# A change to a kernel

A Trainium2 kernel in Tile. Each change is traced through the code before it is run; then its result is given, and at the end why.

## The inputs

From the reference program:

~~~python
D_MODEL = 1024
BATCH = 1
SEQ = 1024
DEPTH = 1
DEC_BATCH = 8
DEC_SEQ = 16
PAST_LEN = 128
CHUNK = 64
MIX_WIDTH = D_MODEL
HEAD_DIM = 64
RWKV_WIDTH = MIX_WIDTH // 2
RWKV_HEADS = RWKV_WIDTH // HEAD_DIM
ATT_WIDTH = MIX_WIDTH - RWKV_WIDTH
ATT_HEADS = ATT_WIDTH // HEAD_DIM
DECAY_LORA = 64
ICLR_LORA = 64
GATE_LORA = 128
RWKV_COLS = 3 * RWKV_WIDTH + DECAY_LORA + ICLR_LORA + GATE_LORA
RWKV_SPLITS = [RWKV_WIDTH, 2 * RWKV_WIDTH, 3 * RWKV_WIDTH,
               3 * RWKV_WIDTH + DECAY_LORA, 3 * RWKV_WIDTH + DECAY_LORA + ICLR_LORA]
ATT_COLS = 3 * ATT_WIDTH
IN_COLS = RWKV_COLS + ATT_COLS
LEFT_CHUNKS = 8
ATT_WINDOW = LEFT_CHUNKS * CHUNK
BAND = ATT_WINDOW + CHUNK
REL_MAX = 128
N_REL = 2 * REL_MAX + 1
D_FF = 2816
NORM_EPS = 1e-5
GN_EPS = 64e-5
NEG_INF = -1e30
kernel_name = "rwkv7_chunkband_hymba_macaron_step"
_first_inputs = setup_inputs
_narrow_inputs = setup_inputs
~~~

## The kernel

This version passes the check below. Parts that the changes do not touch are left out, as marked.

~~~python
import math
from contextlib import ExitStack
import concourse.bass as bass
import concourse.tile as tile
from concourse import mybir
from concourse.masks import make_identity
from concourse._compat import with_exitstack
F32 = mybir.dt.float32
F32R = mybir.dt.float32r
AF = mybir.ActivationFunctionType
ALU = mybir.AluOpType
AX = mybir.AxisListType
PSUM = bass.MemoryType.PSUM
P = 128
DM = 1024
KC = DM // P
NPT = 8
NT = 9
T = NT * P
TG = 384
DFF = 2816
NF = DFF // P
NB, NQ = 8, 16
HD = 64
NPAIR = 4
NH = 2 * NPAIR
NRC = 14
L = 32
NG = 5
NCK = 8 * NG
SPAN = 1 + 1024 + NB * (NQ + 1)
DECAY = math.exp(-0.5)
NEG = -1e30
# ... lines 34 to 37 left out
def _flat(t):
    return t.rearrange("p c l -> p (c l)")
PARTS = ((0, 320), (640, 256))
HEAD_ORDER = (0, 2, 4, 6, 1, 3, 5, 7)
HEADS = (slice(0, HD), slice(HD, P))
QK = [(p, kind) for p in range(NPAIR) for kind in range(2)]
NQK = 8
def _bank(k, name):
    return k.psum.tile([P, 512], F32, tag=k.ptag, name=name)
def _constants(k, a):
    nc = k.nc
    c = k.const
    def t(shape, name):
        return c.tile(shape, F32, tag=name, name=name)
    k.ident = t([P, P], "ident")
    make_identity(nc, k.ident)
    k.mhalf = t([P, 8], "mhalf")
    nc.gpsimd.memset(k.mhalf, -0.5)
    k.vec = t([P, V_N], "vec")
def _vectors(k, parts, queue):
    nc = k.nc
    r, n = parts[0][0], sum(x[1] for x in parts)
    rows = k.h.tile([n, P], F32, tag="vrows", bufs=1, name="vrows")
    for r0, m, ap in parts:
        queue.dma_start(rows[r0 - r:r0 - r + m, :], ap.rearrange("(c p) -> c p", p=P))
    ps = _bank(k, "ps_v")
    nc.tensor.transpose(ps[:, :n], rows, k.ident[:n, :n])
    nc.vector.tensor_copy(k.vec[:, r:r + n], ps[:, :n])
def _more_vectors(k, a):
    nc = k.nc
    def t(shape, name):
        return k.const.tile(shape, F32, tag=name, name=name)
# ... lines 70 to 80 left out
def _bias_tables(k, a):
    nc = k.nc
    _more_vectors(k, a)
    yield
    room = k.xgp.tile([P, KC * TG], F32, tag="xg", bufs=6, name="room")
    tab = room[:8, 0:257]
    nc.scalar.dma_start(tab, a["rel_bias"][0])
    ext = room[:8, 384:768]
    nc.gpsimd.memset(ext, 0.0)
    nc.vector.tensor_scalar(ext[:, 127:384], tab, tab[:, 0:1], None, ALU.subtract)
    extd = k.tc.dram_tile([8, 384], F32, name="ext_d")
    nc.scalar.dma_start(extd, ext)
    k.maskb = room[:, 768:768 + P].rearrange("p (b q) -> p b q", q=NQ)
    nc.gpsimd.memset(k.maskb, 0.0)
    for step, base in ((-1, 0), (1, NQ - 1)):
        nc.gpsimd.affine_select(
            out=k.maskb, in_=k.maskb, pattern=[[step * NQ, NB], [0, NQ]], compare_op=ALU.is_ge,
            fill=NEG, base=base, channel_multiplier=-step)
    for p in range(NPAIR):
        yield
        buf = k.xgp.tile([P, KC * TG], F32, tag="xg", bufs=6, name="bias")
        rows = buf[:, 0:768]
        near = buf[:, 768:1280].rearrange("p (h c) -> p h c", h=2)
        samp = buf[:, 1280:1792].rearrange("p (h c) -> p h c", h=2)
        new = buf[:, 1792:1792 + 288].rearrange("p (h c) -> p h c", h=2)
        nc.scalar.dma_start(
            rows, extd[2 * p:2 * p + 2].rearrange("h c -> (h c)")[None, :].to_broadcast([P, 768]))
        sk = k.tc.dram_tile([P, 768], F32, name=f"skew{p}")
        nc.scalar.dma_start(sk, rows)
        nc.scalar.dma_start(near, bass.AP(sk.tensor, sk.offset + 127, [[767, P], [384, 2], [1, 256]]))
        for b in range(NB):
            nc.scalar.dma_start(new[b * NQ:(b + 1) * NQ],
                                bass.AP(sk.tensor, sk.offset + 127, [[767, NQ], [384, 2], [1, 144]]))
        nc.vector.memset(near[0:64, :, 192:256], NEG)
        for h in range(2):
            nc.vector.tensor_copy(samp[:, h, 0:P], new[:, h, 0:P])
            nc.vector.tensor_tensor(
                samp[:, h, P:].rearrange("p (b q) -> p b q", q=NQ),
                new[:, h, None, P:P + NQ].to_broadcast([P, NB, NQ]), k.maskb, ALU.add)
        k.bias[p] = k.tc.dram_tile([P, 4, 256], F32, name=f"bias{p}")
        nc.scalar.dma_start(k.bias[p].rearrange("p h c -> p (h c)"), buf[:, 768:1792])
def _split(k, dst, raw):
    k.nc.scalar.activation(dst[:, 0], raw, AF.Copy)
    k.nc.gpsimd.tensor_tensor(dst[:, 1], raw, dst[:, 0].bitcast(F32), ALU.subtract)
def _load_w(k, src, shape, rearr, **kw):
    raw = k.w.tile([P] + shape, F32, tag="raw", bufs=k.nraw, name="raw")
    k.wq.dma_start(raw, src.rearrange(rearr, **kw) if rearr else src)
    pool, nspl = k.spl
    d = pool.tile([P, 2] + shape, F32R, tag="spl", bufs=nspl, name="spl")
    _split(k, d, raw)
    return d
def _cols(k, w, f0):
    return _load_w(k, w[:, f0:f0 + P], [KC, P], "(c p) f -> p c f", p=P)
def _rms(k, x, junk):
    nc = k.nc
    ss = k.sm.tile([P, 1], F32, tag="ss", name="ss")
    rs = k.sm.tile([P, 1], F32, tag="rs", name="rs")
    nc.scalar.activation(junk, x, AF.Square, accum_out=ss)
    nc.vector.tensor_scalar(rs, ss, 1.0 / DM, 1e-5, ALU.mult, ALU.add)
    nc.gpsimd.tensor_tensor(ss, rs, k.mhalf[:, 0:1], ALU.pow)
    return ss
def _xg_tile(k):
    return k.xgp.tile([P, KC, TG], F32R, tag="xg", bufs=6, name="xg")
def _norm_t(k, v0, rooms):
    nc = k.nc
    for g in range(3):
        xns = []
        for i in range(3 * g, 3 * g + 3):
            xn = next(rooms)
            rs = _rms(k, k.x[i], xn)
            nc.vector.tensor_scalar(xn, k.x[i], rs, None, ALU.mult)
            xns.append(xn)
        hi, lo = _xg_tile(k), _xg_tile(k)
        for c in range(KC):
            ps = k.psum.tile([P, 512], F32, tag="g", name="ps_n")
            for j in range(3):
                nc.tensor.transpose(ps[:, j * P:(j + 1) * P], xns[j][:, c * P:(c + 1) * P], k.ident)
            gain = k.vec[:, v0 + c:v0 + c + 1]
            nc.scalar.activation(hi[:, c], ps[:, :TG], AF.Copy, scale=gain)
            nc.vector.scalar_tensor_tensor(
                lo[:, c], ps[:, :TG], gain, hi[:, c].bitcast(F32), ALU.mult, ALU.subtract)
        k.xg.append((hi, lo))
        yield
def _mm_cols(k, ps, w, g):
    while len(k.xg) <= g:
        next(k.norm)
    hi, lo = k.xg[g]
    mm = k.nc.tensor.matmul
    for c in range(KC):
        mm(ps, w[:, 0, c], hi[:, c], start=c == 0, stop=False)
        mm(ps, w[:, 0, c], lo[:, c], start=False, stop=False)
        mm(ps, w[:, 1, c], hi[:, c], start=False, stop=c == KC - 1)
def _x_forms(k, part, xns):
    nc = k.nc
    o, n = PARTS[part]
    F = k.F[part]
    def turned(c, half):
        ps = _bank(k, "ps_n")
        t = o + half * n
        end = t + n
        while t < end:
            i, r = divmod(t, P)
            m = min(P - r, end - t)
            at = t - o - half * n
            nc.tensor.transpose(ps[:, at:at + m], xns[i - o // P][r:r + m, c * P:c * P + P],
                                k.ident[r:r + m, r:r + m])
            t += m
        return ps[:, :n]
    for c in range(4):
        buf = k.bsp.tile([P, k.bsw], F32, tag=k.bst, bufs=k.nbs, name="bs")
        bs = buf[:, :4 * n].rearrange("p (j n) -> p j n", n=n)
        x11, x12, x21, x22 = [turned(cc, half) for cc, half in ((c, 0), (c, 1), (c + 4, 0), (c + 4, 1))]
        for j, ps in enumerate((x11, x21, x22)):
            nc.scalar.activation(F[:, 0, j, c], ps, AF.Copy)
            nc.vector.tensor_tensor(F[:, 1, j, c], ps, F[:, 0, j, c].bitcast(F32), ALU.subtract)
        sub = lambda out, x, y: nc.vector.tensor_tensor(bs[:, out], x, y, ALU.subtract)
        nc.scalar.activation(bs[:, 2], x12, AF.Copy)
        sub(0, bs[:, 2], x11)
        sub(1, x22, bs[:, 0])
        sub(2, x22, bs[:, 2])
        sub(3, x21, bs[:, 1])
        nc.scalar.activation(F[:, 0, 3:7, c], bs, AF.Copy)
        nc.gpsimd.tensor_tensor(F[:, 1, 3:7, c], bs, F[:, 0, 3:7, c].bitcast(F32), ALU.subtract)
def _w_forms(k, src):
    nc = k.nc
    raw = k.w.tile([P, KC, 2 * P], F32, tag="raw", bufs=2, name="raw")
    nc.sync.dma_start(raw, src.rearrange("(c p) f -> p c f", p=P))
    a11, a12 = raw[:, 0:4, 0:P], raw[:, 4:8, 0:P]
    a21, a22 = raw[:, 0:4, P:2 * P], raw[:, 4:8, P:2 * P]
    def form(x):
        d = k.w.tile([P, 2, 4, P], F32R, tag="frm", bufs=7, name="frm")
        nc.scalar.activation(d[:, 0], x, AF.Copy)
        nc.gpsimd.tensor_tensor(d[:, 1], x, d[:, 0].bitcast(F32), ALU.subtract)
        return d
    def comb(x, y, op):
        d = k.w.tile([P, 4, P], F32, tag="cmb", bufs=3, name="cmb")
        nc.vector.tensor_tensor(d, x, y, op)
        return d
    yield form(a11), 0, "a"
    s1 = comb(a21, a22, ALU.add)
    yield form(s1), 3, "c"
    s2 = comb(s1, a11, ALU.subtract)
    yield form(s2), 4, "a"
    yield form(a12), 1, "b"
    yield form(comb(a11, a21, ALU.subtract)), 5, "a"
    yield form(comb(a12, s2, ALU.subtract)), 2, "c"
    yield form(a22), 6, "a"
def _gate_up(k, wg, wu, hd, m, begun=None):
    nc = k.nc
    hs = [k.hx.tile([P, 2, 2, n], F32, tag=f"hs{p}", bufs=1, name="hs") for p, (o, n) in enumerate(PARTS)]
    for up, w in enumerate((wg, wu)):
        forms = begun if begun and not up else list(_w_forms(k, w[:, 2 * m * P:2 * m * P + 2 * P]))
        state = [{}, {}]
        turns = [(t, p) for t in range(7) for p in range(2)]
        if m == 0 or (up and m == NF // 2 - 1):
            turns = [(t, p) for p in range(2) for t in range(7)]
        for t, p in turns:
            frm, j, bank = forms[t]
            n = PARTS[p][1]
            st = state[p]
            new = bank not in st
            if new:
                ps = k.psum.tile([P, 512], F32, tag="a" if bank == "a" else "bc", bufs=4, name="pa" if bank == "a" else "pb")
                st[bank] = ps[:, :n]
            ps = st[bank]
            F = k.F[p]
            for c in range(4):
                kw = dict(skip_group_check=True)
                nc.tensor.matmul(ps, frm[:, 0, c], F[:, 0, j, c], start=new and c == 0, stop=False, **kw)
                nc.tensor.matmul(ps, frm[:, 0, c], F[:, 1, j, c], start=False, stop=False, **kw)
                nc.tensor.matmul(ps, frm[:, 1, c], F[:, 0, j, c], start=False, stop=c == 3, **kw)
            scale = 0.5 if up else 1.0
            def keep(name):
                r = k.w.tile([P, 320], F32, tag="r", bufs=4, name="r")[:, :n]
                nc.scalar.activation(r, ps, AF.Copy, scale=scale)
                st[name] = r
            def whole(r, f, half):
                h = hs[p][:, f, half]
                y = k.hx.tile([P, k.ny], F32, tag="y", bufs=2, name="y")[:, :n]
                nc.vector.scalar_tensor_tensor(y, ps, scale, st[r], ALU.mult, ALU.add)
                if up:
                    nc.gpsimd.tensor_tensor(h, h, y, ALU.mult)
                else:
                    nc.scalar.activation(h, y, AF.Silu)
            if t == 0:
                keep("m1")
            elif t == 1:
                keep("m5")
            elif t == 2:
                keep("u2")
            elif t == 3:
                whole("m1", 0, 0)
            elif t == 4:
                whole("m5", 1, 1)
            elif t == 5:
                whole("u2", 0, 1)
            else:
                h = hs[p][:, 1, 0]
                if up:
                    nc.vector.scalar_tensor_tensor(h, ps, scale, h, ALU.mult, ALU.mult)
                    o = PARTS[p][0]
                    (nc.scalar if m == NF // 2 - 1 else nc.sync).dma_start(hd[m][:, :, o:o + 2 * n], hs[p].rearrange("p f h n -> p f (h n)"))
                else:
                    nc.scalar.activation(h, ps, AF.Silu)
def _gain(k, src, pool, tag):
    gain = pool.tile([P, DM], F32, tag=tag, bufs=1, name="gain")
    k.nc.scalar.dma_start(gain, src[None, :].to_broadcast([P, DM]))
    return gain
def _gate_up_pool(k, s, pool):
    k.hx = pool(s, "hx")
    k.w = pool(s, "wa")
    k.psum, k.ptag = pool(s, "psum_a", space=PSUM, bufs=4), "a"
def _down_w(k, wd, f, pool, n):
    raw = k.w.tile([P, DM], F32, tag="raw", bufs=k.nraw, name="raw")
    k.nc.sync.dma_start(raw, wd[f * P:(f + 1) * P, :])
    d = pool.tile([P, 2, DM], F32R, tag="spl", bufs=n, name="spl")
    _split(k, d, raw)
    return d
def _down(k, s, pool, wd, hd, xd, done, beside=(), then=None):
    nc = k.nc
    mm = nc.tensor.matmul
    beside = iter(beside)
    w2 = pool(s, "wb")
    k.h = pool(s, "hb")
    k.xp = pool(s, "xb")
    k.psum, k.ptag = pool(s, "psum_b", space=PSUM, bufs=8), "g"
    for m in range(NF // 2):
        raw = k.h.tile([P, 2, T], F32, tag="hr", bufs=1, name="hr")
        nc.sync.dma_start(raw, hd[m])
        h = k.h.tile([P, 2, 2, T], F32R, tag="h", bufs=2, name="h")
        for f in range(2):
            nc.scalar.activation(h[:, 0, f], raw[:, f], AF.Copy)
            nc.gpsimd.tensor_tensor(h[:, 1, f], raw[:, f], h[:, 0, f].bitcast(F32), ALU.subtract)
        d = [_down_w(k, wd, 2 * m, k.w, 3), _down_w(k, wd, 2 * m + 1, w2, 2)]
        if m == 0:
            k.x = [k.xp.tile([P, DM], F32, tag=f"x{i}", name="x") for i in range(NT)]
            for i in range(NT):
                nc.sync.dma_start(k.x[i], xd[i])
        if m:
            next(beside, None)
        if m == NF // 2 - 1 and then is not None:
            then()
        for i in range(NT):
            a = slice(i * P, (i + 1) * P)
            for n in range(2):
                b = slice(512 * n, 512 * n + 512)
                ps = k.psum.tile([P, 512], F32, tag="g", name="pd")
                for f in range(2):
                    mm(ps, h[:, 0, f, a], d[f][:, 0, b], start=f == 0, stop=False)
                    mm(ps, h[:, 0, f, a], d[f][:, 1, b], start=False, stop=False)
                    mm(ps, h[:, 1, f, a], d[f][:, 0, b], start=False, stop=f == 1)
                xs = k.x[i][:, b]
                nc.vector.tensor_tensor(xs, ps, xs, ALU.add)
            if m == NF // 2 - 1:
                done(i)
def _shift_mix(k, out, cur, prev, c):
    nc = k.nc
    nc.scalar.activation(out, prev, AF.Copy, scale=k.vec[:, V_MU + c:V_MU + c + 1])
    nc.vector.scalar_tensor_tensor(out, cur, k.omu[:, c:c + 1], out, ALU.mult, ALU.add)
def _sample_view(t):
    return t[:, 1025:SPAN].rearrange("p (b l) -> p b l", l=NQ + 1)
def _project(k, a):
# ... lines 343 to 346 left out
    k.kso = io.tile([P, NH, HD], F32, tag="kso", bufs=1, name="kso")
    st = pr.tile([NB * NRC, P], F32, tag="st", bufs=1, name="st")
    nc.scalar.dma_start(st, a["state_shift"][0].rearrange("b (c p) -> (b c) p", p=P))
    ps = k.psum.tile([P, 512], F32, tag="g", name="ps_st")
    nc.tensor.transpose(ps[:, :NB * NRC], st, k.ident[:NB * NRC, :NB * NRC])
    stt = pr.tile([P, NB, NRC], F32, tag="stt", bufs=1, name="stt")
    nc.vector.tensor_copy(stt.rearrange("p b c -> p (b c)"), ps[:, :NB * NRC])
    last = pr.tile([P, NB + 1, NRC], F32, tag="last", bufs=1, name="last")
    def shifted(c):
        wt = k.first.pop(0) if k.first else _cols(k, w, c * P)
        pt = pr.tile([P, SPAN], F32, tag="pt", bufs=4, name="pt")
# ... lines 358 to 360 left out
        for g in range(3):
            ps = k.psum.tile([P, 512], F32, tag="g", name="ps_p")
# ... lines 363 to 372 left out
    def low(c, **kw):
        pt = shifted(c)
        sv = _sample_view(pt)
        m = pr.tile([P, T], F32, name="low", **kw)
        _shift_mix(k, m[:, :1024], pt[:, 1:1025], pt[:, 0:1024], c)
        ms = m[:, 1024:].rearrange("p (b l) -> p b l", l=NQ)
        _shift_mix(k, ms, sv[:, :, 1:], sv[:, :, :NQ], c)
        return m
    wa = low(12, tag="low", bufs=2)
# ... lines 382 to 385 left out
    k.begun, k.scaled = [], []
# ... lines 387 to 398 left out
    ps = k.psum.tile([P, 512], F32, tag="g", name="ps_l")
    nl = (NB + 1) * NRC
    nc.tensor.transpose(ps[:nl, :P], last.rearrange("p b c -> p (b c)"), k.ident)
    lt = pr.tile([nl, P], F32, tag="st", bufs=1, name="lt")
# ... lines 403 to 405 left out
def _attention_inputs(k, a):
# ... lines 407 to 415 left out
    for half in range(2):
        cols = slice(v0 + 256 * half, v0 + 256 * half + 256)
        wv = [_load_w(k, w[4 * P * j:4 * P * (j + 1), cols], [4, 256], "(c p) f -> p c f", p=P) for j in range(2)]
        for i in range(NT):
            hi, lo = k.xg[i // 3]
            s = slice((i % 3) * P, (i % 3) * P + P)
            ps = k.psum.tile([P, 512], F32, tag="g", name="ps_av")
# ... lines 423 to 427 left out
            t = io.tile([P, 4, HD], F32, tag="ev", bufs=4, name="vt")
# ... lines 429 to 436 left out
def _caches_out(k, name, t, heads=slice(0, NH)):
    for b in range(NB):
        k.aq.dma_start(k.o[name][0, b, heads].rearrange("h t d -> t h d"), t[b * NQ:(b + 1) * NQ])
def _attention_in(k, w, p, kind):
# ... lines 441 to 443 left out
    def tile(dt, name):
        return k.io.tile([P, TG], dt, tag="ev", bufs=4, name=name)
    d = k.tc.dram_tile([2, 2, HD, T], F32, name=f"qk{kind}{p}")
    (k.kd if kind else k.qd)[p] = d
    for g in range(3):
        s = slice(g * TG, g * TG + TG)
        ps = k.psum.tile([P, 512], F32, tag="g", name="ps_qk")
        _mm_cols(k, ps[:, :TG], wt, g)
        hi, lo = tile(F32R, "qkh"), tile(F32R, "qkl")
# ... lines 453 to 458 left out
        raw = tile(F32, "qk")
# ... lines 460 to 464 left out
        tiles = (4, 5) if g == 1 else (6, 7, 8)
        tp = k.psum.tile([P, 512], F32, tag="g", name="ps_ko")
# ... lines 467 to 476 left out
def _prepare_constants(k, a):
    nc = k.nc
    def t(shape, name):
        return k.pr.tile(shape, F32, tag=name, bufs=1, name=name)
# ... lines 481 to 508 left out
def _rwkv_prepare(k, p, low, pr, pk, pv):
    for g in range(NG):
        q = _prepare_tokens(k, p, g, low, pr, pk, pv)
        _prepare_more(k)
        k.begun.append(q)
def _prepare_more(k):
    if k.scaled:
        _prepare_products(k, k.scaled.pop(0))
    if k.begun:
        _prepare_chunks(k, k.begun[0])
        k.scaled.append(k.begun.pop(0))
def _prep_bank(k, name):
    return k.psr.tile([P, 512], F32, tag="r", bufs=3, name=name)
def _prepare_tokens(k, p, g, low, pr, pk, pv):
# ... lines 523 to 532 left out
    def tmp(name, l=ln):
        return k.pr.tile([P, 8, l], F32, tag="t", bufs=k.nt, name=name)
# ... lines 535 to 548 left out
    ps = _prep_bank(k, "ps_wa")
# ... lines 550 to 566 left out
    q.ps = _prep_bank(k, "ps_k")
    for j in range(nt):
        mm(q.ps[:, 256 + 2 * j:258 + 2 * j], _flat(q.kk)[:, j * P:(j + 1) * P], k.bones2, start=True, stop=True)
    q.rn = k.pr.tile([P, 4], F32, tag="rn", bufs=2, name="rn")
# ... lines 571 to 573 left out
def _prepare_chunks(k, q):
# ... lines 575 to 581 left out
    def col(r0):
        return k.vec[:, r0 + p:r0 + p + 1]
    def unit(name):
        return k.pr.tile([P, 8, 2 * L], F32, tag="u", bufs=k.nu, name=name)
    rnb = k.pr.tile([P, 4, HD], F32, tag="t", bufs=k.nt, name="rnb")
# ... lines 587 to 604 left out
def _prepare_products(k, q):
# ... lines 606 to 612 left out
    def col(r0):
        return k.vec[:, r0 + p:r0 + p + 1]
    def unit(name):
        return k.pr.tile([P, 8, 2 * L], F32, tag="u", bufs=k.nu, name=name)
    ps = _prep_bank(k, "ps_g")
# ... lines 618 to 628 left out
    ps = _prep_bank(k, "ps_t")
# ... lines 630 to 634 left out
    ps = _prep_bank(k, "ps_vt")
    for j in range(2):
        nc.tensor.transpose(ps[:, j * P:(j + 1) * P], _flat(q.v)[:, j * P:(j + 1) * P], k.ident)
    vt = k.pr.tile([P, 2, P], F32, tag="vtok", bufs=2, name="vtok")
    nc.scalar.activation(_flat(vt), ps[:, :256], AF.Copy)
    k.dq.dma_start(k.vmd[g][:, :, cs], vt)
    ps = _prep_bank(k, "ps_gl")
    t0 = 256 * g
    pg, pb = ps[:, 0:n], ps[:, 256:256 + n].rearrange("p (c l) -> p c l", l=ln)
    mm(pg, k.gw[:, cs], k.gate[:, t0:t0 + n], start=True, stop=True)
    mm(pb, k.bones, r, start=True, stop=True)
    gb = k.pr.tile([P, 2, 8 * L], F32, tag="u", bufs=k.nu, name="gb")
# ... lines 647 to 652 left out
def _invert(k, *parts):
    nc = k.nc
    am = k.iv.tile([P, L, L], F32, tag="inv_a", bufs=k.niv, name="inv_a")
    w = k.iv.tile([P, L, L], F32, tag="inv_w", bufs=k.niv, name="inv_w")
# ... lines 657 to 663 left out
    for s in range(L - 1):
        r, m = s + 1, L - 1 - s
        u = k.iv.tile([P, r, m], F32, tag="inv_t", bufs=2, name="inv_t")
# ... lines 667 to 671 left out
def _chunk_constants(k, a):
    nc = k.nc
    def t(shape, name):
        return k.rw.tile(shape, F32, tag=name, bufs=1, name=name)
    k.wst = [t([P, NPAIR, 2, 2, P], f"wst{i}") for i in range(2)]
    for w in k.wst:
        nc.vector.tensor_copy(w[0:HD].rearrange("r p e i (h d) -> r (p e i h) d", d=HD),
                              k.ident[0:HD, None, 0:HD].to_broadcast([HD, 4 * NH, HD]))
def _rwkv_load(k, i):
# ... lines 681 to 685 left out
    if j == 0:
        k.tt = rw.tile([P, 2, 8, L], F32, tag="tt", bufs=2, name="tt")
        nc.sync.dma_start(k.tt.rearrange("s a c t -> s (a c t)"), k.inv[:, :, g].rearrange("b s x t -> (b s) (x t)"))
    q.tt = k.tt[:, :, cj]
    q.mov = rw.tile([P, 4, NH, HD], F32, tag="mov", bufs=2, name="mov")
    nc.sync.dma_start(q.mov[HD:HD + L].rearrange("r c h d -> r c (h d)"),
                      k.vmd[g][:, j].rearrange("(c r) x -> r c x", r=L))
    q.wout = rw.tile([P, NH, 4, 2 * L], F32, tag="wout", bufs=2, name="wout")
# ... lines 694 to 701 left out
    q.gb = rw.tile([P, NPAIR, 2, n], F32, tag="gb", bufs=2, name="gb")
    nc.sync.dma_start(q.gb.rearrange("p b g t -> p (b g) t"), k.gb[:, :, :, t0:t0 + n].rearrange("p b g t -> p (b g) t"))
    return q
def _post_bank(k, name):
    return k.psc.tile([P, 512], F32, tag="p", bufs=1, name=name)
def _sample_states(k, a, j, mov):
    nc = k.nc
    for p in range(NPAIR):
        sin = k.rw.tile([P, 4, HD], F32, tag="sin", bufs=4, name="sin")
        nc.sync.dma_start(sin, a["state_wkv"][0, 4 * j:4 * j + 4, 2 * p:2 * p + 2].rearrange("b h v k -> (h v) b k"))
        ps = _post_bank(k, "ps_si")
        for b in range(4):
            nc.tensor.transpose(ps[0:HD, b * P:(b + 1) * P], sin[:, b], k.ident)
        nc.scalar.copy(mov[0:HD, :, 2 * p:2 * p + 2].rearrange("r b h d -> r b (h d)"),
                       ps[0:HD].rearrange("p (b x) -> p b x", x=P))
def _rwkv_run(k, a, i, pq, q, nq):
# ... lines 718 to 720 left out
    q.y = rw.tile([P, 4, 2, HD], F32, tag="y", bufs=2, name="y")
    post = iter(()) if pq is None else _rwkv_post(k, i - 1, pq)
    fin = None
    if i == 7:
        fin = rw.tile([HD, 1, NH, HD], F32, tag="y", bufs=2, name="fin")
    for c in range(4):
# ... lines 727 to 735 left out
        wx = rw.tile([P, 2, HD], F32, tag="wx", bufs=2, name="wx")
# ... lines 737 to 745 left out
        py = _post_bank(k, "ps_yc")[:, :P].rearrange("p (a d) -> p a d", a=2)
# ... lines 747 to 764 left out
        for _ in _rwkv_post(k, i, q):
# ... lines 766 to 771 left out
def _state_out(k, st, dst):
    nc = k.nc
    n = st.shape[1]
    for p in range(NPAIR):
        ps = _post_bank(k, "ps_so")
        for b in range(n):
            nc.tensor.transpose(ps[:, b * HD:(b + 1) * HD], st[0:HD, b, 2 * p:2 * p + 2].rearrange("r h d -> r (h d)"),
                                k.ident[0:HD, 0:HD])
        so = k.rw.tile([P, 4, HD], F32, tag="so", bufs=2, name="so")
        nc.scalar.activation(_flat(so[:, :n]), ps[:, :n * HD], AF.Copy)
        nc.sync.dma_start(dst(p).rearrange("b h v k -> (h v) b k"), so[:, :n])
def _rwkv_post(k, i, q):
# ... lines 784 to 787 left out
    m = rw.tile([P, NH], F32, tag="gn_m", bufs=2, name="gn_m")
# ... lines 789 to 791 left out
    sq = rw.tile([P, NH, HD], F32, tag="gn_sq", bufs=1, name="gn_sq")
    nc.scalar.activation(sq, y, AF.Square)
    yield
    s = rw.tile([P, NH], F32, tag="gn_s", bufs=2, name="gn_s")
# ... lines 796 to 802 left out
    ps = _post_bank(k, "ps_y")
    for c in range(4):
        nc.tensor.transpose(ps[:, c * P:(c + 1) * P], y[:, c], k.ident)
    o = rw.tile([P, NPAIR, 4 * ln], F32, tag="yo", bufs=1, name="yo")
# ... lines 807 to 815 left out
def _rwkv(k, a):
    _chunk_constants(k, a)
    k.cbank = k.psc.tile([P, 512], F32, tag="c", bufs=1, name="ps_c")
    n = 2 * NG
    pq, q = None, _rwkv_load(k, 0)
    k.nc.vector.memset(q.mov[0:HD, 0], 0.0)
    for i in range(n):
        nq = _rwkv_load(k, i + 1) if i + 1 < n else None
        _rwkv_run(k, a, i, pq, q, nq)
        pq, q = q, nq
        yield
def _attention_load(k, p):
    at = k.at
    dq = k.aq
    q = _K()
    q.ks = [at.tile([P, T], F32R, tag="kt", bufs=4, name="kt") for h in range(2)]
    q.v = at.tile([P, NT, P], F32, tag="v", bufs=2, name="v")
    q.bias = at.tile([P, 4, 256], F32, tag="bias", bufs=k.nbias, name="bias")
    q.qs = []
    for c in range(3):
        s = slice(TG * c, TG * c + TG)
        q.qs.append(at.tile([P, 2, 2, TG], F32R, tag="q", bufs=3, name="q"))
# ... lines 838 to 850 left out
def _sample_load(k, p, a, q):
    at = k.at
    qn = at.tile([P, 4, 2, NQ], F32, tag="qs", bufs=1, name="qs")
    k.aq.dma_start(qn.rearrange("p b e l -> p (b e l)"), k.qs[p])
    q.qz = at.tile([P, 4, 2, 2, NQ], F32, tag="z", bufs=1, name="qz")
# ... lines 856 to 858 left out
    q.ck = at.tile([P, NB, 2, HD], F32, tag="ck", bufs=1, name="ck")
    q.cv = at.tile([P, NB, 2, HD], F32, tag="cv", bufs=1, name="cv")
# ... lines 861 to 863 left out
    q.kc = at.tile([P, NB, P], F32, tag="kc", bufs=1, name="kc")
def _sample_keys(k, q, b):
    ps = k.psum.tile([P, 512], F32, tag="a", bufs=2, name="ps_kc")
    for j in range(4):
        k.nc.tensor.transpose(ps[:, j * P:j * P + P], q.ck[:, b + j].rearrange("p h d -> p (h d)"), k.ident)
    k.nc.vector.tensor_copy(_flat(q.kc[:, b:b + 4]), ps)
def _attention_scores(k, q, i, h):
    nc = k.nc
    mm = nc.tensor.matmul
    at = k.at
# ... lines 874 to 876 left out
    def scores(ps, c0, n):
        for j in range(2):
            mm(ps, q.qs[i // 3][:, j, h, t:t + P], q.ks[h][:, c0:c0 + n], start=j == 0, stop=j == 1)
    ps = k.psum.tile([P, 1024], F32, tag="s", bufs=2, name="ps_s")
# ... lines 881 to 898 left out
    nm = at.tile([P, 1], F32, tag="nm", bufs=4, name="nm")
    nc.vector.tensor_reduce(nm, ps[:, :n], AX.X, ALU.max, negate=True)
    u.e = at.tile([P, 5 * P], F32, tag="e", bufs=2, name="e")
    sm = at.tile([P, 1], F32, tag="sum", bufs=4, name="sum")
# ... lines 903 to 906 left out
def _attention_turn(k, u):
    nc = k.nc
    u.pt = k.at.tile([P, 5 * P], F32, tag="ptr", bufs=4, name="ptr")
    for c0 in range(0, u.n, 512):
        c1 = min(u.n, c0 + 512)
        pp = k.psum.tile([P, 512], F32, tag="a", bufs=2, name="ps_pt")
        for j in range(c0, c1, P):
            nc.tensor.transpose(pp[:, j - c0:j - c0 + P], u.e[:, j:j + P], k.ident)
        nc.scalar.copy(u.pt[:, c0:c1], pp[:, :c1 - c0])
def _attention_out(k, p, us):
    nc = k.nc
    mm = nc.tensor.matmul
    po = k.psum.tile([P, 512], F32, tag="a", bufs=2, name="ps_o")
# ... lines 920 to 935 left out
    if j == 0:
        k.am = k.at.tile([P, 3, P], F32, tag="am", bufs=2, name="am")
# ... lines 938 to 961 left out
def _out_weights(k, w, cs):
    return [_load_w(k, w[c * P:(c + 1) * P, :], [DM], None) for c in cs]
def _mix_load(k, x, xd, i):
    g, j = divmod(i, 3)
    mix = k.w.tile([P, KC, P], F32, tag="raw", bufs=k.nraw, name="mix")
    k.nc.sync.dma_start(mix, k.mixd[g][:, :, j * P:j * P + P])
    k.nc.sync.dma_start(x, xd[i])
    return mix
def _mix_split(k, mix):
    nc = k.nc
    s = k.mxp.tile([P, 2, KC, P], F32R, tag="mx", bufs=2, name="mx")
    nc.scalar.activation(s[:, 0], mix, AF.Copy)
    nc.vector.tensor_tensor(s[:, 1], mix, s[:, 0].bitcast(F32), ALU.subtract)
    return s
def _out_proj(k, ws, s, x, steps=((0, KC),)):
    nc = k.nc
    mm = nc.tensor.matmul
    bank = [k.psum.tile([P, 512], F32, tag="g", name="ps_wo") for n in range(2)]
# ... lines 980 to 992 left out
def tile_encoder_step(ctx: ExitStack, tc: tile.TileContext, *aps):
# ... lines 994 to 1000 left out
    k.nraw, k.nspl, k.nt, k.nu = 2, 4, 20, 7
    def pool(stack, name, side="left", **kw):
        kw.setdefault("bufs", 1)
        return stack.enter_context(tc.tile_pool(name=name, side=side, reuse_waits="tile", **kw))
    def x_rows(i):
        return a["x_prompt"][0, i * P:(i + 1) * P, :] if i < NPT else a["x_sample"].rearrange("b t d -> (b t) d")
    k.const = ctx.enter_context(tc.tile_pool(name="const", bufs=1))
    k.sm = ctx.enter_context(tc.tile_pool(name="sm", bufs=4))
    xd = [tc.dram_tile([P, DM], F32, name=f"xd{i}") for i in range(NT)]
    k.pc = k.const.tile([P, NPAIR, NCK], F32, name="pc")
# ... lines 1011 to 1018 left out
    with ExitStack() as s_rw, ExitStack() as s_xg:
        hd = [tc.dram_tile([P, 2, T], F32, name=f"hd{m}") for m in range(NF // 2)]
        w = [a[f"w_ff1_{name}"][0] for name in ("gate", "up", "down")]
        with ExitStack() as s:
            fp = [pool(s, f"f{p}") for p in range(2)]
            k.F = [fp[p].tile([P, 2, 7, 4, n], F32R, name="F") for p, (o, n) in enumerate(PARTS)]
            k.ny = 4 * PARTS[0][1]
            _gate_up_pool(k, s, pool)
            k.bsp, k.bst, k.nbs, k.bsw = k.hx, "y", 2, k.ny
            _constants(k, a)
            gain = _gain(k, a["norm_ff1"][0], k.hx, "hs1")
            for p, tiles in enumerate((range(5), range(5, 9))):
                xns = []
                for i in tiles:
                    x = k.w.tile([P, DM], F32, tag="frm", bufs=7, name="xn")
                    nc.sync.dma_start(x, x_rows(i))
                    junk = k.hx.tile([P, 4 * 320], F32, tag="hs0", bufs=1, name="junk")
                    rs = _rms(k, x, junk[:, :DM])
                    nc.vector.scalar_tensor_tensor(x, x, rs, gain, ALU.mult, ALU.mult)
                    xns.append(x)
                _x_forms(k, p, xns)
            for m in range(NF // 2):
                _gate_up(k, w[0], w[1], hd, m)
        k.xgp = pool(s_xg, "xg1", "right")
        k.w = pool(s_xg, "w2", "right")
        k.nraw, k.spl = 2, (k.w, 3)
        with ExitStack() as s:
            k.xg = []
            norm = None
            def rooms():
                t = k.h.tile([P, 2 * 2 * T], F32, tag="h", bufs=2, name="xn")
                for j in range(4):
                    yield t[:, j * DM:(j + 1) * DM]
                t = k.h.tile([P, 2 * T], F32, tag="hr", bufs=1, name="xn")
                for j in range(2):
                    yield t[:, j * DM:(j + 1) * DM]
                t = k.h.tile([P, 2 * 2 * T], F32, tag="h", bufs=2, name="xn")
                for j in range(4):
                    yield t[:, j * DM:(j + 1) * DM]
            def done(i):
                nc.scalar.dma_start(xd[i], k.x[i])
                if i in (4, 7):
                    next(norm)
            def then():
                nonlocal norm
                norm = _norm_t(k, V_MIX, rooms())
            _down(k, s, pool, w[2], hd, [x_rows(i) for i in range(NT)], done, _bias_tables(k, a), then)
            next(norm)
            k.first = [_cols(k, a["w_in"][0], c * P) for c in (12, 13)]
        s_pr = ExitStack()
        k.pr = pool(s_pr, "pr")
        k.psr = pool(s_pr, "psum_r", space=PSUM, bufs=3)
        k.io = pool(s_xg, "io", "right")
        k.psum = pool(s_xg, "psum_g", space=PSUM, side="right", bufs=5)
        k.iv = pool(s_xg, "iv", "right")
        k.niv = 2
        k.wq = nc.sync
        _prepare_constants(k, a)
        _project(k, a)
# ... lines 1078 to 1083 left out
        for _ in range(3):
# ... lines 1085 to 1087 left out
        k.nraw, k.nspl = 2, 4
        s3 = ctx.enter_context(ExitStack())
        k.w = pool(s3, "w3", "right")
        k.spl = (k.w, k.nspl)
# ... lines 1092 to 1103 left out
    hd = [tc.dram_tile([P, 2, T], F32, name=f"he{m}") for m in range(NF // 2)]
    w = [a[f"w_ff2_{name}"][0] for name in ("gate", "up", "down")]
    with ExitStack() as s:
        fp = [pool(s, "f0")]
        k.F = [fp[0].tile([P, 2, 7, 4, PARTS[0][1]], F32R, name="F")]
        k.hx = pool(s, "hx")
        k.ny = DM
        with ExitStack() as sx:
            xa = pool(sx, "xa")
            k.mxp = k.bsp = pool(sx, "mx")
            k.bst, k.nbs, k.bsw = "bs", 1, 4 * PARTS[0][1]
            s_ps = s.enter_context(ExitStack())
            k.psum, k.ptag = pool(s_ps, "psum3", space=PSUM, bufs=8), "g"
            s_wx = ExitStack()
            k.wx = pool(s_wx, "wx", "right")
            k.spl = (k.wx, KC - k.nspl)
            xs = [xa.tile([P, DM], F32, tag=f"x{i}", name="x") for i in range(5)]
            xs += [k.hx.tile([P, 4 * n], F32, tag=f"hs{p}", bufs=1, name="x")[:, :DM] for p, (o, n) in enumerate(PARTS)]
            xs += [k.hx.tile([P, DM], F32, tag="y", bufs=2, name="x") for _ in range(2)]
# ... lines 1123 to 1130 left out
            for i in range(NT):
# ... lines 1132 to 1143 left out
                rs = _rms(k, x, k.mxp.tile([P, 4 * 320], F32, tag="bs", bufs=1, name="junk")[:, :DM])
                nc.vector.scalar_tensor_tensor(x, x, rs, gain, ALU.mult, ALU.mult)
                xns.append(x)
                if i == 5:
                    _x_forms(k, 0, xns[:5])
            s_wx.close()
            s3.close()
            fp.append(pool(s, "f1", "right"))
            k.F.append(fp[1].tile([P, 2, 7, 4, PARTS[1][1]], F32R, name="F"))
            k.bsp, k.nbs, k.bsw = pool(s, "bs2", "right"), 2, 4 * PARTS[1][1]
        k.w = pool(s, "wa")
        forms = list(_w_forms(k, w[0][:, 0:2 * P]))
        _x_forms(k, 1, xns[5:])
        s_ps.close()
        k.psum, k.ptag = pool(s, "psum_a", space=PSUM, bufs=4), "a"
        for m in range(NF // 2):
            _gate_up(k, w[0], w[1], hd, m, forms if m == 0 else None)
    with ExitStack() as s:
        def finish(i):
            y = k.w.tile([P, DM], F32, tag="raw", bufs=k.nraw, name="y")
            rs = _rms(k, k.x[i], y)
            nc.vector.scalar_tensor_tensor(y, k.x[i], rs, gain, ALU.mult, ALU.mult)
            if i < NPT:
                nc.sync.dma_start(o["y_p"][0, i * P:(i + 1) * P, :], y)
            else:
                nc.sync.dma_start(o["y_s"].rearrange("b t d -> (b t) d"), y)
        k.w = pool(s, "w4")
        gp = pool(s, "gain", "right")
        gain = gp.tile([P, DM], F32, tag="gain", bufs=1, name="gain")
        nc.sync.dma_start(gain, a["norm_final"][None, :].to_broadcast([P, DM]))
        _down(k, s, pool, w[2], hd, xd, finish)
_INS = ["x_prompt", "x_sample", "state_shift", "state_wkv", "cache_attn_k", "cache_attn_v",
# ... lines 1176 to 1178 left out
_OUTS = [(1, 1024, 1024), (8, 16, 1024),
         (1, 1, 1792), (1, 1, 8, 64, 64), (1, 1, 8, 512, 64), (1, 1, 8, 512, 64),
         (1, 8, 1792), (1, 8, 8, 64, 64), (1, 8, 8, 16, 64), (1, 8, 8, 16, 64)]
def kernel(**inputs):
# ... lines 1183 to 1189 left out
    for name in _INS:
        a = _np.ascontiguousarray(inputs[name])
        arrays[f"in_{name}_dram"] = a
        args.append(nc.dram_tensor(f"in_{name}_dram", a.shape, _mybir.dt.from_np(a.dtype), kind="ExternalInput").ap())
    for i, shape in enumerate(_OUTS):
        args.append(nc.dram_tensor(f"out_{i}_dram", shape, _mybir.dt.float32, kind="ExternalOutput").ap())
# ... lines 1196 to 1200 left out
~~~

## The check

Each version is built for the chip and then run in the instruction-level simulator with its race detector on. The run must end, and the outputs must be finite and agree with the reference within bounds. A version can fail by a data race, a semaphore race, a deadlock, NaN or inf, wrong values, a read of memory that it has not written, or a refusal by the build. The simulator fills memory that was never written with NaN and refuses most reads of bytes that still belong to an earlier tile. Tile gives a tile its slot at its first write; tiles of one tag take their slots in the order in which the code first writes them, while other ready work may be reordered; a deadlock over slots is found when the kernel is built.

## Change 1, to the kernel above

~~~diff
--- before.py
+++ after.py
@@ -43,7 +43,7 @@
 QK = [(p, kind) for p in range(NPAIR) for kind in range(2)]
 NQK = 8
 def _bank(k, name):
-    return k.psum.tile([P, 512], F32, tag=k.ptag, name=name)
+    return k.psum.tile([P, 512], F32, tag=k.ptag, bufs=k.pbufs, name=name)
 def _constants(k, a):
     nc = k.nc
     c = k.const
@@ -150,9 +150,10 @@
             rs = _rms(k, k.x[i], xn)
             nc.vector.tensor_scalar(xn, k.x[i], rs, None, ALU.mult)
             xns.append(xn)
+        yield
         hi, lo = _xg_tile(k), _xg_tile(k)
         for c in range(KC):
-            ps = k.psum.tile([P, 512], F32, tag="g", name="ps_n")
+            ps = _bank(k, "ps_n")
             for j in range(3):
                 nc.tensor.transpose(ps[:, j * P:(j + 1) * P], xns[j][:, c * P:(c + 1) * P], k.ident)
             gain = k.vec[:, v0 + c:v0 + c + 1]
@@ -173,9 +174,9 @@
 def _x_forms(k, part, xns):
     nc = k.nc
     o, n = PARTS[part]
-    F = k.F[part]
+    FX, FT = k.F[part]
     def turned(c, half):
-        ps = _bank(k, "ps_n")
+        ps = k.turn(part, c)
         t = o + half * n
         end = t + n
         while t < end:
@@ -191,16 +192,21 @@
         bs = buf[:, :4 * n].rearrange("p (j n) -> p j n", n=n)
         x11, x12, x21, x22 = [turned(cc, half) for cc, half in ((c, 0), (c, 1), (c + 4, 0), (c + 4, 1))]
         for j, ps in enumerate((x11, x21, x22)):
-            nc.scalar.activation(F[:, 0, j, c], ps, AF.Copy)
-            nc.vector.tensor_tensor(F[:, 1, j, c], ps, F[:, 0, j, c].bitcast(F32), ALU.subtract)
+            nc.scalar.activation(FX[:, 0, j, c], ps, AF.Copy)
+            nc.vector.tensor_tensor(FX[:, 1, j, c], ps, FX[:, 0, j, c].bitcast(F32), ALU.subtract)
         sub = lambda out, x, y: nc.vector.tensor_tensor(bs[:, out], x, y, ALU.subtract)
         nc.scalar.activation(bs[:, 2], x12, AF.Copy)
         sub(0, bs[:, 2], x11)
         sub(1, x22, bs[:, 0])
         sub(2, x22, bs[:, 2])
         sub(3, x21, bs[:, 1])
-        nc.scalar.activation(F[:, 0, 3:7, c], bs, AF.Copy)
-        nc.gpsimd.tensor_tensor(F[:, 1, 3:7, c], bs, F[:, 0, 3:7, c].bitcast(F32), ALU.subtract)
+        nc.scalar.activation(FT[:, 0, :, c], bs, AF.Copy)
+        hi = FT[:, 0, :, c].bitcast(F32)
+        nc.vector.tensor_tensor(FT[:, 1, 0, c], bs[:, 0], hi[:, 0], ALU.subtract)
+        nc.gpsimd.tensor_tensor(FT[:, 1, 1:4, c], bs[:, 1:4], hi[:, 1:4], ALU.subtract)
+        yield
+def _form_tile(pool, part, forms):
+    return pool.tile([P, 2, forms, 4, PARTS[part][1]], F32R, tag=f"F{forms}", bufs=1, name="F")
 def _w_forms(k, src):
     nc = k.nc
     raw = k.w.tile([P, KC, 2 * P], F32, tag="raw", bufs=2, name="raw")
@@ -225,30 +231,38 @@
     yield form(comb(a11, a21, ALU.subtract)), 5, "a"
     yield form(comb(a12, s2, ALU.subtract)), 2, "c"
     yield form(a22), 6, "a"
-def _gate_up(k, wg, wu, hd, m, begun=None):
+def _gate_up(k, wg, wu, hd, m, between=None):
     nc = k.nc
     hs = [k.hx.tile([P, 2, 2, n], F32, tag=f"hs{p}", bufs=1, name="hs") for p, (o, n) in enumerate(PARTS)]
     for up, w in enumerate((wg, wu)):
-        forms = begun if begun and not up else list(_w_forms(k, w[:, 2 * m * P:2 * m * P + 2 * P]))
+        source = _w_forms(k, w[:, 2 * m * P:2 * m * P + 2 * P])
+        forms = [] if m == 0 and not up else list(source)
         state = [{}, {}]
         turns = [(t, p) for t in range(7) for p in range(2)]
         if m == 0 or (up and m == NF // 2 - 1):
             turns = [(t, p) for p in range(2) for t in range(7)]
+        if m == 0 and not up:
+            turns = [(t, p) for p in range(2) for t in range(k.lead)]
+            turns += [(t, p) for t in range(k.lead, 7) for p in range(2)]
         for t, p in turns:
+            if m == 0 and not up and (t, p) == (0, 1):
+                between()
+            if t == len(forms):
+                forms.append(next(source))
             frm, j, bank = forms[t]
             n = PARTS[p][1]
             st = state[p]
             new = bank not in st
             if new:
-                ps = k.psum.tile([P, 512], F32, tag="a" if bank == "a" else "bc", bufs=4, name="pa" if bank == "a" else "pb")
-                st[bank] = ps[:, :n]
+                tag = "a" if bank == "a" else "bc"
+                st[bank] = k.psum.tile([P, 512], F32, tag=f"{tag}{p}", bufs=2, name="pa" if bank == "a" else "pb")[:, :n]
             ps = st[bank]
-            F = k.F[p]
+            F, jj = (k.F[p][0], j) if j < 3 else (k.F[p][1], j - 3)
             for c in range(4):
                 kw = dict(skip_group_check=True)
-                nc.tensor.matmul(ps, frm[:, 0, c], F[:, 0, j, c], start=new and c == 0, stop=False, **kw)
-                nc.tensor.matmul(ps, frm[:, 0, c], F[:, 1, j, c], start=False, stop=False, **kw)
-                nc.tensor.matmul(ps, frm[:, 1, c], F[:, 0, j, c], start=False, stop=c == 3, **kw)
+                nc.tensor.matmul(ps, frm[:, 0, c], F[:, 0, jj, c], start=new and c == 0, stop=False, **kw)
+                nc.tensor.matmul(ps, frm[:, 0, c], F[:, 1, jj, c], start=False, stop=False, **kw)
+                nc.tensor.matmul(ps, frm[:, 1, c], F[:, 0, jj, c], start=False, stop=c == 3, **kw)
             scale = 0.5 if up else 1.0
             def keep(name):
                 r = k.w.tile([P, 320], F32, tag="r", bufs=4, name="r")[:, :n]
@@ -256,7 +270,7 @@
                 st[name] = r
             def whole(r, f, half):
                 h = hs[p][:, f, half]
-                y = k.hx.tile([P, k.ny], F32, tag="y", bufs=2, name="y")[:, :n]
+                y = k.hx.tile([P, k.ny], F32, tag="y", bufs=k.nyb, name="y")[:, :n]
                 nc.vector.scalar_tensor_tensor(y, ps, scale, st[r], ALU.mult, ALU.add)
                 if up:
                     nc.gpsimd.tensor_tensor(h, h, y, ALU.mult)
@@ -286,13 +300,16 @@
     gain = pool.tile([P, DM], F32, tag=tag, bufs=1, name="gain")
     k.nc.scalar.dma_start(gain, src[None, :].to_broadcast([P, DM]))
     return gain
-def _gate_up_pool(k, s, pool):
-    k.hx = pool(s, "hx")
-    k.w = pool(s, "wa")
-    k.psum, k.ptag = pool(s, "psum_a", space=PSUM, bufs=4), "a"
-def _down_w(k, wd, f, pool, n):
+def _gate_up_banks(k, s, pool):
+    k.psum = pool(s, "psum_a", space=PSUM)
+    def turn(part, c):
+        tag = ("a", "bc")[c // 4] + str(1 if part else c % 2)
+        return k.psum.tile([P, 512], F32, tag=tag, bufs=2, name="ps_n")
+    k.turn = turn
+def _down_w(k, wd, f):
     raw = k.w.tile([P, DM], F32, tag="raw", bufs=k.nraw, name="raw")
     k.nc.sync.dma_start(raw, wd[f * P:(f + 1) * P, :])
+    pool, n = k.dspl[f % len(k.dspl)]
     d = pool.tile([P, 2, DM], F32R, tag="spl", bufs=n, name="spl")
     _split(k, d, raw)
     return d
@@ -300,31 +317,39 @@
     nc = k.nc
     mm = nc.tensor.matmul
     beside = iter(beside)
-    w2 = pool(s, "wb")
-    k.h = pool(s, "hb")
+    k.hp = hp = [pool(s, "ha")]
+    k.h = hp[0]
+    if len(k.dspl) == 1:
+        k.dspl.append((pool(s, "wb"), 2))
+    hp.append(pool(s, "hb"))
     k.xp = pool(s, "xb")
-    k.psum, k.ptag = pool(s, "psum_b", space=PSUM, bufs=8), "g"
+    k.psum, k.ptag, k.pbufs = pool(s, "psum_b", space=PSUM), "g", 8
+    def x_load(i):
+        k.x.append(k.xp.tile([P, DM], F32, tag=f"x{i}", bufs=1, name="x"))
+        nc.sync.dma_start(k.x[i], xd[i])
+    k.x = []
     for m in range(NF // 2):
-        raw = k.h.tile([P, 2, T], F32, tag="hr", bufs=1, name="hr")
+        raw = hp[0].tile([P, 2, T], F32, tag="hr", bufs=1, name="hr")
         nc.sync.dma_start(raw, hd[m])
-        h = k.h.tile([P, 2, 2, T], F32R, tag="h", bufs=2, name="h")
+        h = hp[m % 2].tile([P, 2, 2, T], F32R, tag="h", bufs=1, name="h")
         for f in range(2):
             nc.scalar.activation(h[:, 0, f], raw[:, f], AF.Copy)
             nc.gpsimd.tensor_tensor(h[:, 1, f], raw[:, f], h[:, 0, f].bitcast(F32), ALU.subtract)
-        d = [_down_w(k, wd, 2 * m, k.w, 3), _down_w(k, wd, 2 * m + 1, w2, 2)]
+        d = [_down_w(k, wd, f) for f in (2 * m, 2 * m + 1)]
         if m == 0:
-            k.x = [k.xp.tile([P, DM], F32, tag=f"x{i}", name="x") for i in range(NT)]
-            for i in range(NT):
-                nc.sync.dma_start(k.x[i], xd[i])
+            for i in range(2):
+                x_load(i)
         if m:
             next(beside, None)
         if m == NF // 2 - 1 and then is not None:
             then()
         for i in range(NT):
+            if m == 0 and i + 2 < NT:
+                x_load(i + 2)
             a = slice(i * P, (i + 1) * P)
             for n in range(2):
                 b = slice(512 * n, 512 * n + 512)
-                ps = k.psum.tile([P, 512], F32, tag="g", name="pd")
+                ps = _bank(k, "pd")
                 for f in range(2):
                     mm(ps, h[:, 0, f, a], d[f][:, 0, b], start=f == 0, stop=False)
                     mm(ps, h[:, 0, f, a], d[f][:, 1, b], start=False, stop=False)
@@ -1019,57 +1044,71 @@
     with ExitStack() as s_rw, ExitStack() as s_xg:
         hd = [tc.dram_tile([P, 2, T], F32, name=f"hd{m}") for m in range(NF // 2)]
         w = [a[f"w_ff1_{name}"][0] for name in ("gate", "up", "down")]
-        with ExitStack() as s:
-            fp = [pool(s, f"f{p}") for p in range(2)]
-            k.F = [fp[p].tile([P, 2, 7, 4, n], F32R, name="F") for p, (o, n) in enumerate(PARTS)]
-            k.ny = 4 * PARTS[0][1]
-            _gate_up_pool(k, s, pool)
-            k.bsp, k.bst, k.nbs, k.bsw = k.hx, "y", 2, k.ny
+        with ExitStack() as sr, ExitStack() as s:
+            k.F = [(_form_tile(pool(sr, "fx", "right"), 0, 3), _form_tile(pool(s, "ft"), 0, 4))]
+            f1 = pool(s, "f1")
+            k.F.append((_form_tile(f1, 1, 3), _form_tile(f1, 1, 4)))
+            k.ny, k.nyb = 4 * PARTS[0][1], 3
+            k.hx = pool(s, "hx")
+            k.w = pool(s, "wa")
+            k.bsp, k.bst, k.nbs, k.bsw = k.hx, "y", 3, k.ny
+            k.lead = 3
+            _gate_up_banks(k, s, pool)
             _constants(k, a)
             gain = _gain(k, a["norm_ff1"][0], k.hx, "hs1")
-            for p, tiles in enumerate((range(5), range(5, 9))):
+            def norm_part(p):
                 xns = []
-                for i in tiles:
+                for i in (range(5), range(5, 9))[p]:
                     x = k.w.tile([P, DM], F32, tag="frm", bufs=7, name="xn")
                     nc.sync.dma_start(x, x_rows(i))
                     junk = k.hx.tile([P, 4 * 320], F32, tag="hs0", bufs=1, name="junk")
                     rs = _rms(k, x, junk[:, :DM])
                     nc.vector.scalar_tensor_tensor(x, x, rs, gain, ALU.mult, ALU.mult)
                     xns.append(x)
-                _x_forms(k, p, xns)
+                return xns
+            xns = norm_part(0)
+            part = _x_forms(k, 0, xns)
+            xns = norm_part(1)
+            for _ in part:
+                pass
             for m in range(NF // 2):
-                _gate_up(k, w[0], w[1], hd, m)
-        k.xgp = pool(s_xg, "xg1", "right")
+                _gate_up(k, w[0], w[1], hd, m, lambda: [None for _ in _x_forms(k, 1, xns)])
         k.w = pool(s_xg, "w2", "right")
         k.nraw, k.spl = 2, (k.w, 3)
+        k.dspl = [k.spl]
+        k.xgp = pool(s_xg, "xg1", "right")
         with ExitStack() as s:
             k.xg = []
             norm = None
             def rooms():
-                t = k.h.tile([P, 2 * 2 * T], F32, tag="h", bufs=2, name="xn")
+                t = k.hp[1].tile([P, 2 * 2 * T], F32, tag="h", bufs=1, name="xn")
                 for j in range(4):
                     yield t[:, j * DM:(j + 1) * DM]
-                t = k.h.tile([P, 2 * T], F32, tag="hr", bufs=1, name="xn")
+                t = k.hp[0].tile([P, 2 * T], F32, tag="hr", bufs=1, name="xn")
                 for j in range(2):
                     yield t[:, j * DM:(j + 1) * DM]
-                t = k.h.tile([P, 2 * 2 * T], F32, tag="h", bufs=2, name="xn")
-                for j in range(4):
+                k.first = [_cols(k, a["w_in"][0], c * P) for c in (12, 13)]
+                t = k.w.tile([P, 2 * DM], F32, tag="spl", bufs=3, name="xn")
+                for j in range(2):
                     yield t[:, j * DM:(j + 1) * DM]
+                yield k.w.tile([P, DM], F32, tag="raw", bufs=k.nraw, name="xn")
             def done(i):
                 nc.scalar.dma_start(xd[i], k.x[i])
+                if i in (2, 5, 8):
+                    next(norm)
                 if i in (4, 7):
                     next(norm)
             def then():
                 nonlocal norm
                 norm = _norm_t(k, V_MIX, rooms())
             _down(k, s, pool, w[2], hd, [x_rows(i) for i in range(NT)], done, _bias_tables(k, a), then)
-            next(norm)
-            k.first = [_cols(k, a["w_in"][0], c * P) for c in (12, 13)]
+            k.norm = norm
         s_pr = ExitStack()
         k.pr = pool(s_pr, "pr")
         k.psr = pool(s_pr, "psum_r", space=PSUM, bufs=3)
         k.io = pool(s_xg, "io", "right")
         k.psum = pool(s_xg, "psum_g", space=PSUM, side="right", bufs=5)
+        k.pbufs = 5
         k.iv = pool(s_xg, "iv", "right")
         k.niv = 2
         k.wq = nc.sync
@@ -1104,16 +1143,17 @@
     hd = [tc.dram_tile([P, 2, T], F32, name=f"he{m}") for m in range(NF // 2)]
     w = [a[f"w_ff2_{name}"][0] for name in ("gate", "up", "down")]
     with ExitStack() as s:
-        fp = [pool(s, "f0")]
-        k.F = [fp[0].tile([P, 2, 7, 4, PARTS[0][1]], F32R, name="F")]
+        f0 = pool(s, "f0")
+        k.F = [(_form_tile(f0, 0, 3), _form_tile(f0, 0, 4))]
         k.hx = pool(s, "hx")
-        k.ny = DM
+        k.ny, k.nyb = DM, 2
         with ExitStack() as sx:
             xa = pool(sx, "xa")
             k.mxp = k.bsp = pool(sx, "mx")
             k.bst, k.nbs, k.bsw = "bs", 1, 4 * PARTS[0][1]
             s_ps = s.enter_context(ExitStack())
-            k.psum, k.ptag = pool(s_ps, "psum3", space=PSUM, bufs=8), "g"
+            k.psum, k.ptag, k.pbufs = pool(s_ps, "psum3", space=PSUM, bufs=8), "g", 8
+            k.turn = lambda part, c: _bank(k, "ps_n")
             s_wx = ExitStack()
             k.wx = pool(s_wx, "wx", "right")
             k.spl = (k.wx, KC - k.nspl)
@@ -1144,20 +1184,21 @@
                 rs = _rms(k, x, k.mxp.tile([P, 4 * 320], F32, tag="bs", bufs=1, name="junk")[:, :DM])
                 nc.vector.scalar_tensor_tensor(x, x, rs, gain, ALU.mult, ALU.mult)
                 xns.append(x)
-                if i == 5:
-                    _x_forms(k, 0, xns[:5])
+                if i == 4:
+                    part = _x_forms(k, 0, xns[:5])
+                elif i > 4:
+                    next(part)
             s_wx.close()
             s3.close()
-            fp.append(pool(s, "f1", "right"))
-            k.F.append(fp[1].tile([P, 2, 7, 4, PARTS[1][1]], F32R, name="F"))
+            f1 = pool(s, "f1", "right")
+            k.F.append((_form_tile(f1, 1, 3), _form_tile(f1, 1, 4)))
             k.bsp, k.nbs, k.bsw = pool(s, "bs2", "right"), 2, 4 * PARTS[1][1]
+            s_ps.close()
         k.w = pool(s, "wa")
-        forms = list(_w_forms(k, w[0][:, 0:2 * P]))
-        _x_forms(k, 1, xns[5:])
-        s_ps.close()
-        k.psum, k.ptag = pool(s, "psum_a", space=PSUM, bufs=4), "a"
+        k.lead = 7
+        _gate_up_banks(k, s, pool)
         for m in range(NF // 2):
-            _gate_up(k, w[0], w[1], hd, m, forms if m == 0 else None)
+            _gate_up(k, w[0], w[1], hd, m, lambda: [None for _ in _x_forms(k, 1, xns[5:])])
     with ExitStack() as s:
         def finish(i):
             y = k.w.tile([P, DM], F32, tag="raw", bufs=k.nraw, name="y")
@@ -1168,6 +1209,7 @@
             else:
                 nc.sync.dma_start(o["y_s"].rearrange("b t d -> (b t) d"), y)
         k.w = pool(s, "w4")
+        k.nraw, k.dspl = 2, [(k.w, 4)] * 2
         gp = pool(s, "gain", "right")
         gain = gp.tile([P, DM], F32, tag="gain", bufs=1, name="gain")
         nc.sync.dma_start(gain, a["norm_final"][None, :].to_broadcast([P, DM]))
~~~

### Trace

1. The diff, in order.
- `_bank` passes `bufs=k.pbufs`. `_norm_t` gains a `yield` after the row norms and uses `_bank`.
- `_x_forms` becomes a generator. It takes banks from `k.turn` and writes a split pair FX (forms 0-2) and FT (forms 3-6). One of its subtractions moves to vector.
- `_gate_up` makes its first weight forms lazily, orders m=0 by `k.lead`, calls `between()` at (0,1), and uses tags a0, a1, bc0, bc1 with 2 banks each. `y` takes `k.nyb`.
- `_gate_up_banks` replaces `_gate_up_pool`. `_down_w` reads `k.dspl`. `_down` splits `h` over pools ha and hb and loads x two tiles ahead.
- Phase 1 has pools fx, ft and f1, 3 `y` buffers, and norms part 1 before forming part 0. Pools w2 and xg1 swap order. `rooms` and `done` change, and the last norm group is left to `k.norm`.
- Phase 2 interleaves part 0 forms with rows 5-8, closes `s_ps` earlier, and moves part 1 forms into `between`. The last down projection uses w4 with 4 `spl` slots.

2. PSUM size. psum_a has four tags of 2 banks, so 8 banks. psum_b has one tag "g" with `bufs=8`, and the printed users there go through `_bank`. psum_g holds 5 and psum_r 3, and `k.pbufs = 5` is set beside psum_g. Each totals 8.

3. Does the new `norm_part(1)` lock the `frm` slots? There are 7. Part 0 takes five, and rows 5 and 6 take the other two. Rows 7 and 8 need slots of rows 0 and 1, whose transposes are written later in `for _ in part: pass`. Those transposes need rows 0-4, banks and `y` slots, none of which depend on rows 7 or 8. The two loads and what reads them stay back, and other ready work may go ahead. After part 0, two of its five slots go to rows 7 and 8, leaving three.

4. Lead 3 in phase 1. Turns are (0,0),(1,0),(2,0), then (0,1),(1,1),(2,1), then (3,0),(3,1) and so on. `t == len(forms)` appends at t=0, 1, 2 for p=0, taking exactly the three free slots. `between()` runs before (0,1), so the transposes of rows 5-8 depend on no fourth form. Form 3 takes a slot they free. At (0,1), len is 3 and nothing is appended; (3,0) appends form 3 and (6,0) form 6. The `cmb` tiles number four over 3 slots, and s1 is free after s2 and its form.

5. The `r` slots: 4. The order is p0 m1, m5, u2, then p1 m1, m5, u2. The fifth waits for p0's `whole("m1")` at t=3. That needs only p0's bank "b", form 3, and a `y` and `hs0` slot. Does any of these wait for p1's m5? Bank b is the second bc0 bank; form 3 comes from part 1 rows; `y` follows part 1's `bs` tiles. No. The sixth gets a slot from (3,1) or (4,0), and (3,1) uses the other bc1 bank. No cycle.

6. The banks in `turn`. For part 0, c=0 draws x11 and x12 from a0, x21 and x22 from bc0; c=1 uses a1 and bc1; c=2 returns to a0. For part 1 it is always a1 and bc1, two each, and no step holds more than two per tag. p=0 matmuls use only a0 and bc0, so part 1 transposes do not wait for p=0's accumulators.

7. Accumulation. The first matmul in each new bank has `start=new and c == 0`, and later forms add to it after `keep` has read it. The split operand maps j=3..6 to FT index 0..3, the same order as `bs` 0..3. `hi[:, 0]` with `bs[:, 0]` and `hi[:, 1:4]` with `bs[:, 1:4]` cover all four low parts. All are SBUF tensors, legal for vector and gpsimd.

8. Phase 2 with lead 7: all seven p=0 turns come before `between()`. The p=0 `whole` needs `y` and `hs0`, which xs[7], xs[8] and xs[5] occupy until the part 1 transposes. Can those run first? They use a1 and bc1, bs2 (2 slots), f1 and finished rows. `frm` is not involved, since the rows are in hx. So they are ready while `whole` waits, and then free the slots. The 7 forms exactly fill `frm` and stay for p=1; the up forms come after.

9. Part 0 in phase 2: created at i=4 after row 4 is appended, then `next(part)` at i=5, 6, 7, 8. That gives c=0, 1, 2, 3, each complete before its yield. All of F0 is traced before xa closes. `bs` alternates with `junk` on one slot, each used up before the next. Lines of this loop are left out; the printed ones agree.

10. Space. Phase 1: fx 30720 + ft 40960 + f1 57344 + hx (5120+4096+15360=24576) + wa (28672+16384+6144+5120=56320) = 209920 bytes. The limit is about 208 KiB, by the Trainium skill's page on SBUF. Const and sm are partly unseen. Phase 2 of the passing version sums to f0 71680 + f1 57344 + hx 17408 + bs2 8192 + wa 56320 = 210944 with the same const and sm, so these are at most 2048. Phase 1 then needs at most 211968 and fits.

11. Space in the first `_down`: ha 9216+18432+512, hb 18432, wb 16384, xb 36864, w2 32768, xg1 73728, together 206336, equal to the earlier version. It fits.

12. `_down` loops. m=0 loads x0 and x1, then i=0 loads x2, and i=6 loads x8; i=7 and 8 load none. Each `k.x[i]` exists before its add. `h` alternates ha, hb; m=10 uses ha. `rooms` takes hb's `h`, last used at m=9, so its slot frees before the last block.

13. The norm generator. done(2) norms x0-x2, done(4) transposes g0, done(5) norms x3-x5, done(7) transposes g1, done(8) norms x6-x8. Rooms: x0-x3 in hb, x4 and x5 in `hr`, then x6 and x7 in `spl`, x8 in `raw`: nine yields for nine calls.

14. Do rows 6-8 outlive `_down`? hb, ha and xb close, but these rows are in `k.w` = w2, held by s_xg. `spl` has 3 slots: two `k.first` weights and this room. The room may wait for m=10's even weight, whose last matmul (i=8) precedes done(8). In `raw`, the row follows two weight loads.

15. Who triggers g2? `_mm_cols` has `while len(k.xg) <= g: next(k.norm)`, and `k.norm = norm` is set. The call inside `shifted` is left out; its loop over g with `ps_p` is printed. Weight 12 is already in `k.first`, so the first g=2 needs no slot held by rows 6-8. `_attention_inputs` indexes `k.xg[2]` directly; its call is not printed, while `_project` is called right after the set-up. The xg tiles are the same six as before.

16. Final phase: `k.dspl` has two entries, so no wb is opened. w4 uses raw 8192 and spl 32768; `finish` shares `raw` in order. All operands have writers.

17. Weighing: no fault was found. The riskiest accesses are rows 6-8 read after `_down` closes, closed by their tiles lying in `k.w`, a pool of s_xg, and the slot waits around `between()`, closed by the slot counts of steps 4 and 8 and the separate a1 and bc1 banks. The remaining doubt is the unseen lines. The forecast is that the version passes.

Verdict before the run: it passes the check (chance of passing: 86 in 100).

### Result

The version passed the check. It also gave the right result on a Trainium2 chip.

## Why change 1 passed

A near version deadlocked:

~~~text
DeadlockException: Deadlock detected!
Tile xn_450 (needed by I-451, InstDMACopy from kernel.py::1060) is waiting for a slot of tag 'frm' of pool 'wa' (bufs=7); all of that tag's slots are held by frm_318, frm_323, frm_328, frm_331, frm_336, frm_341, frm_344.
Tile cmb_724 (needed by I-725, InstTensorTensor from kernel.py::223) is waiting for a slot of tag 'cmb' (without tag= or offset=, a tile's tag is its name) of pool 'wa' (bufs=3); all of that tag's slots are held by cmb_706, cmb_711, cmb_719.
[cut]
~~~

From that version to this one (the hunks that bear on the fault; 5 others are left out):

~~~diff
--- before.py
+++ after.py
@@ -236,12 +236,18 @@
     hs = [k.hx.tile([P, 2, 2, n], F32, tag=f"hs{p}", bufs=1, name="hs") for p, (o, n) in enumerate(PARTS)]
     for up, w in enumerate((wg, wu)):
-        forms = list(_w_forms(k, w[:, 2 * m * P:2 * m * P + 2 * P]))
+        source = _w_forms(k, w[:, 2 * m * P:2 * m * P + 2 * P])
+        forms = [] if m == 0 and not up else list(source)
         state = [{}, {}]
         turns = [(t, p) for t in range(7) for p in range(2)]
         if m == 0 or (up and m == NF // 2 - 1):
             turns = [(t, p) for p in range(2) for t in range(7)]
+        if m == 0 and not up:
+            turns = [(t, p) for p in range(2) for t in range(k.lead)]
+            turns += [(t, p) for t in range(k.lead, 7) for p in range(2)]
         for t, p in turns:
             if m == 0 and not up and (t, p) == (0, 1):
                 between()
+            if t == len(forms):
+                forms.append(next(source))
             frm, j, bank = forms[t]
             n = PARTS[p][1]
@@ -1049,7 +1053,6 @@
             k.w = pool(s, "wa")
             k.bsp, k.bst, k.nbs, k.bsw = k.hx, "y", 3, k.ny
-            forms2 = lambda: [None for _ in _x_forms(k, 1, norm_part(1))]
-            ps, run = _gate_up_all(k, s, pool, w, hd, forms2)
-            s.callback(ps.close)
+            k.lead = 3
+            _gate_up_banks(k, s, pool)
             _constants(k, a)
             gain = _gain(k, a["norm_ff1"][0], k.hx, "hs1")
@@ -1064,7 +1067,11 @@
                     xns.append(x)
                 return xns
-            for _ in _x_forms(k, 0, norm_part(0)):
+            xns = norm_part(0)
+            part = _x_forms(k, 0, xns)
+            xns = norm_part(1)
+            for _ in part:
                 pass
-            run()
+            for m in range(NF // 2):
+                _gate_up(k, w[0], w[1], hd, m, lambda: [None for _ in _x_forms(k, 1, xns)])
         k.w = pool(s_xg, "w2", "right")
         k.nraw, k.spl = 2, (k.w, 3)
~~~

The tightest place is tag `frm` of pool `wa` in phase 1, which has 7 slots. It holds both the rows `xn` and the weight forms.

The near version built `forms = list(_w_forms(...))`, so seven forms took every slot. It ran all p=0 turns and only then called `norm_part(1)` inside `between()`. Every form is read again by the p=1 turns, those turns need part 1's `F`, and that needs the rows. The message shows this cycle: `xn_450`, a load, waits for `frm` while seven `frm_` tiles hold it. The wait of `cmb_724` is likely the next list of forms piling up behind the same block.

Here `xns = norm_part(1)` stands before `for _ in part`. Rows 5 and 6 take the two spare slots, and rows 7 and 8 take two that rows 0-4 free. That leaves three, and `k.lead = 3` with `forms.append(next(source))` asks for exactly three forms before `between()` transposes rows 5-8. Those four slots then serve forms 3-6. The separate tags a1 and bc1 let these transposes run without p=0's accumulator banks.

Phase 2 can use `k.lead = 7`, because its part 1 rows lie in `hx`, outside `frm`. The deciding rule, first write in code order within a tag, is the stated Tile rule; the slot holders come from the message.

The trace in hindsight. Steps 3 and 4 decided it: they count seven `frm` slots, four rows and three forms, and place the part 1 transposes before any fourth form. Step 6 closes the banks and step 8 the phase 2 case. A recount gives the same 209920, 210944 and 206336 bytes, nine rooms for nine rows, and four `cmb` tiles over three slots. 

The pass settles the doubts over the sum of at most 211968 bytes in step 10, which rested on unseen constants, and over the partly unseen row loop in step 9. It also settles step 15, where the caller that draws the last norm group is left out. The chip run agreed as well.

To carry over. When a change moves work between two uses of one slot tag, count the tiles of that tag alive at each point in code order, and check that for each next tile at least one of the holders can be released without work that waits for that tile.
